# A change to a kernel

A Trainium2 kernel in raw Bass. Each change is traced through the code before it is run; then its result is given, and at the end why.

## The inputs

From the reference program:

~~~python
D_MODEL = 1024
BATCH = 1
SEQ = 256
DEPTH = 2
Q_BLOCK = 128
NEG_INF = -1e30
FORCE_SEL = 1e9
EPS = 1e-6
NSA_HEADS = 8
NSA_KV_GROUPS = 2
NSA_HPG = NSA_HEADS // NSA_KV_GROUPS
NSA_HEAD_DIM = 64
CMP_LEN = 32
CMP_STRIDE = 16
CMP_RATIO = CMP_LEN // CMP_STRIDE
CMP_HIDDEN = 128
SLC_BLOCK = 64
SLC_RATIO = SLC_BLOCK // CMP_STRIDE
SLC_TOPK = 16
SLC_LOCAL = 2
WINDOW = 512
MLA_HEADS = 8
MLA_Q_RANK = 256
MLA_KV_RANK = 128
MLA_NOPE_DIM = 64
MLA_ROPE_DIM = 32
MLA_QK_DIM = MLA_NOPE_DIM + MLA_ROPE_DIM
MLA_V_DIM = 64
ROPE_THETA = 10000.0
FOX_HEADS = 8
FOX_HEAD_DIM = 64
REL_BUCKETS = 32
REL_MAX_DIST = 128
N_BRANCHES = 3
N_GROUPS = 4
EXPERTS_PER_GROUP = 8
N_EXPERTS = N_GROUPS * EXPERTS_PER_GROUP
TOP_K_IN_GROUP = 2
EXPERT_DIM = 256
MOE_CHUNK = 128
NSA_Q_W = NSA_HEADS * NSA_HEAD_DIM
NSA_KV_W = 3 * 2 * NSA_KV_GROUPS * NSA_HEAD_DIM
NSA_G_W = 3 * NSA_HEADS
FOX_QKV_W = 3 * FOX_HEADS * FOX_HEAD_DIM
MERGE_W = N_BRANCHES * D_MODEL
D_IN = sum(IN_SPLITS)
~~~

The reference program's inputs, by name, type and shape:

~~~text
x: float32 [1, 256, 1024]
positions: int32 [1, 256]
rel_bias: float32 [32, 8]
norm_attn: float32 [2, 1024]
w_in: float32 [2, 1024, 6336]
b_merge: float32 [2, 3072]
cmp_pe: float32 [2, 32, 64]
cmp_k_w1: float32 [2, 2048, 128]
cmp_k_b1: float32 [2, 128]
cmp_k_w2: float32 [2, 128, 64]
cmp_v_w1: float32 [2, 2048, 128]
cmp_v_b1: float32 [2, 128]
cmp_v_w2: float32 [2, 128, 64]
mla_q_norm: float32 [2, 256]
mla_kv_norm: float32 [2, 128]
mla_w_uq: float32 [2, 256, 768]
mla_w_uk: float32 [2, 128, 512]
mla_w_uv: float32 [2, 128, 512]
fox_b_f: float32 [2, 8]
w_o_nsa: float32 [2, 512, 1024]
w_o_mla: float32 [2, 512, 1024]
w_o_fox: float32 [2, 512, 1024]
w_out: float32 [2, 1024, 1024]
norm_ffn: float32 [2, 1024]
moe_w_grp: float32 [2, 1024, 4]
moe_b_grp: float32 [2, 4]
moe_w_router: float32 [2, 1024, 32]
moe_b_router: float32 [2, 32]
moe_w_gate: float32 [2, 32, 1024, 256]
moe_w_up: float32 [2, 32, 1024, 256]
moe_w_down: float32 [2, 32, 256, 1024]
norm_final: float32 [1024]
~~~

## The kernel

This version passes the check below. Parts that the changes do not touch are left out, as marked.

~~~python
from contextlib import ExitStack
import numpy as np
import concourse.bass as bass
from concourse import mybir
from concourse.alu_op_type import AluOpType as ALU
F32 = mybir.dt.float32
I32 = mybir.dt.int32
U32 = mybir.dt.uint32
ACT = mybir.ActivationFunctionType
AX = mybir.AxisListType
ENG = mybir.EngineType
P = 128
D = 1024
T = 256
NT = T // P
DEPTH = 2
KD = D // P
EPS = 1e-6
BIG = 1e30
H = 8
DH = 64
NQ = H * DH
QK = 96
ROPE = 32
HALF = ROPE // 2
CMP = 16
NCMP = T // CMP - 1
HID = 128
NE = 32
NG = 4
F = 256
CAP = 32
NGRP = NE // 4
PASSES = T // CAP
SLOTS = 12
SLOT = 2048
ATT_LOADS = 36
LOADS = ATT_LOADS + 12 * NGRP
AHEAD = 5
TURNS = LOADS // SLOTS
assert LOADS % SLOTS == 0 and ATT_LOADS % SLOTS == 0
C_NQ, C_KC, C_KS, C_KW, C_G = 0, 512, 768, 1024, 1280
C_FQ, C_FK, C_FV, C_FF, C_MG = 1720, 2232, 2744, 3256, 3264
M_CQ, M_CKV, M_KR, M_FF, M_W = 24, 280, 408, 440, 448
L_MPA, L_MPB, L_NQ, L_KC, L_KS, L_KW, L_FQ, L_FK, L_FV, L_UQ, L_MRG, L_OUT = 0, 1, 2, 4, 5, 6, 7, 9, 11, 13, 14, 32
K_ID, K_TRI, K_ONES, K_STRICT, K_IOTA, K_HM, K_OK, K_MASK, K_INV, K_GRP, K_W = (
    0, 128, 256, 384, 512, 576, 584, 616, 872, 888, 920)
OH_W = 384
# ... lines 49 to 64 left out
    def onehot(dist, masked):
        n = np.maximum(dist, 0)
        ratio = np.log(np.maximum(n, 1).astype(np.float32) / np.float32(16)) / np.float32(np.log(8.0))
        large = 16 + (ratio.astype(np.float32) * np.float32(16)).astype(np.int32)
        b = np.where(n < 16, n, np.minimum(large, 31))
        o = np.zeros((33,) + dist.shape, np.float32)
        for i in range(32):
            o[i] = (b == i) & ~masked
        o[32] = masked
        return o
# ... lines 75 to 81 left out
class Chain:
    def __init__(self, eng, sem):
        self.eng, self.sem, self.n = eng, sem, 0
    def __call__(self, ins):
        ins.then_inc(self.sem, 1)
        self.n += 1
        return self.n
    def sync(self, n=None):
        self.eng.wait_ge(self.sem, self.n if n is None else n)
def bc(ap, shape):
    while len(ap.shape) < len(shape):
        ap = ap.unsqueeze(len(ap.shape))
    return ap.broadcast_to(list(shape))
def build(nc, A, out):
    with ExitStack() as ctx:
        program(nc, A, out, ctx)
def program(nc, A, out, ctx):
    def sb(name, shape, dt=F32):
        return ctx.enter_context(nc.sbuf_tensor(name, shape, dt))
    def sem(name):
        return ctx.enter_context(nc.semaphore(name))
    bank = [ctx.enter_context(nc.psum_tensor(f"bank{i}", [P, 512], F32)) for i in range(8)]
# ... lines 104 to 109 left out
    AW = 24448
    arena = sb("arena", [P, AW])
    ident = cst[:, K_ID:K_ID + P]
    table = nc.dram_tensor("bias_table", [H, P, OH_W], F32, kind="Internal").ap()
    def region(at, *dims):
        n = int(np.prod(dims))
        assert at + n <= AW, (at, n)
        v = arena[:, at:at + n]
        if len(dims) == 2:
            v = v.rearrange("p (a b) -> p a b", b=dims[1])
        if len(dims) == 3:
            v = v.rearrange("p (a b c) -> p a b c", b=dims[1], c=dims[2])
        if len(dims) == 4:
            v = v.rearrange("p (a b c d) -> p a b c d", b=dims[1], c=dims[2], d=dims[3])
        return v
    def tiny(at, *dims):
        n = int(np.prod(dims))
        v = small[:, at:at + n]
        assert at + n <= 700
        if len(dims) == 2:
            v = v.rearrange("p (a b) -> p a b", b=dims[1])
        if len(dims) == 3:
            v = v.rearrange("p (a b c) -> p a b c", b=dims[1], c=dims[2])
        return v
# ... lines 134 to 136 left out
    mixT = region(2048, KD, T)
# ... lines 138 to 159 left out
    uv = region(19840, NQ)
    oT = region(21376, 3, 4, T)
    cw1k = region(20352, 16, HID)
    kcp = region(23424, 2, 3, P)
# ... lines 164 to 170 left out
    mexp = region(15232, 4, T)
    mtmp = region(16768, 2, T)
    otmp = region(22400, 512)
    h2 = region(2048, NT, D)
# ... lines 175 to 177 left out
    XT = region(14848, 2, KD, P)
# ... lines 179 to 228 left out
    def csem(name):
        first[name] = sem(name)
        return first[name]
    s_small = csem("small_loaded")
    s_cw1 = csem("compress_w_loaded")
# ... lines 234 to 267 left out
    s_ln = csem("forget_softplus")
    s_gz = csem("gelu_exp_wanted")
    s_gexp = csem("gelu_exp")
    s_sx = csem("cmp_exp_wanted")
    s_sexp = csem("cmp_exp")
    s_pz = csem("pe_block_zeroed")
    s_lf = csem("log_forget_ready")
    s_fb = csem("cum_forget_psum")
    s_fbe = csem("cum_forget_read")
    s_hc = csem("hidden_psum")
    s_hid = csem("hidden_ready")
    s_kv = csem("compressed_psum")
    s_kcT = csem("compressed_ready")
    s_sc = csem("cmp_scores_psum")
    s_pc = csem("cmp_probs_ready")
    s_pct = csem("cmp_probsT_psum")
    s_pcT = csem("cmp_probsT_ready")
    s_oc = csem("cmp_out_psum")
    s_oce = csem("cmp_out_read")
    s_qk = csem("scores_psum")
    s_max = csem("scores_shifted")
    s_exp = csem("probs_ready")
    s_pt = csem("probsT_psum")
    s_ptd = csem("probsT_by_vector")
    s_pta = csem("probsT_by_scalar")
    s_pv = csem("values_summed")
    s_oe = csem("branch_out_read")
    s_ot = csem("outT_psum")
    s_oTe = csem("outT_read_by_vector")
    s_oTa = csem("outT_read_by_scalar")
    s_mg = csem("merge_psum")
    s_mge = csem("merge_exp")
    s_mgd = csem("merge_read")
    s_op = csem("out_projected")
    s_ope = csem("out_added")
    s_wr = csem("router_w_loaded")
    s_lg = csem("logits_psum")
    s_rx = csem("router_exp_wanted")
    s_rxe = csem("router_exp")
    s_sel = csem("selected")
    s_rk = csem("ranks_psum")
    s_S = csem("selection_ready")
    s_sw = csem("weighted_selection")
    s_st = csem("selectionT_psum")
    s_std = csem("selectionT_read_by_vector")
    s_sta = csem("selectionT_read_by_scalar")
    s_yz = csem("zeros_ready")
    s_xg = csem("gathered_psum")
    s_xge = csem("gathered_read")
    s_gu = csem("gate_up_psum")
    s_ge = csem("gate_exp")
    s_hd = csem("expert_hidden")
    s_hdt = csem("expert_hiddenT_psum")
    s_hde = csem("expert_hiddenT_ready")
    s_y = csem("expert_out_psum")
    s_ye = csem("expert_out_read")
    s_dc2 = csem("vector_loop_steps")
    s_scat = csem("group_scattered")
    s_acc = csem("experts_summed")
    s_acd = csem("sum_read_by_vector")
    s_aca = csem("sum_read_by_scalar")
# ... lines 329 to 337 left out
    ALL = [ENG.DVE, ENG.Activation, ENG.PE, ENG.Pool, ENG.SP]
    def w_in_cols(layer, c0, n):
        return A["w_in"][layer].rearrange("(p k) c -> p k c", k=KD)[:, :, c0:c0 + n]
    def slot_cols(n, w):
        return ring[:, n % SLOTS, 0:KD * w].rearrange("p (k c) -> p k c", k=KD)
    def attention_load(sp, layer, n):
        done = landed[n % SLOTS]
        def whole(src, w=256):
            sp.dma_start(slot_cols(n, w), src).then_inc(done, 16)
        if n == L_MPA:
            whole(w_in_cols(layer, C_G, 256))
        elif n == L_MPB:
            sp.dma_start(slot_cols(n, 192)[:, :, 0:184], w_in_cols(layer, C_G + 256, 184)).then_inc(done, 16)
            sp.dma_start(slot_cols(n, 192)[:, :, 184:192], w_in_cols(layer, C_FF, 8)).then_inc(s_mpb, 16)
        elif n in (L_NQ, L_NQ + 1):
            whole(w_in_cols(layer, C_NQ + 256 * (n - L_NQ), 256))
        elif n in (L_KC, L_KS, L_KW):
            whole(w_in_cols(layer, {L_KC: C_KC, L_KS: C_KS, L_KW: C_KW}[n], 256))
        elif n < L_UQ:
            b = {0: C_FQ, 1: C_FK, 2: C_FV}[(n - L_FQ) // 2]
            whole(w_in_cols(layer, b + 256 * ((n - L_FQ) % 2), 256))
        elif n == L_UQ:
            sp.dma_start(ring[:, n % SLOTS, 0:1536],
                         A["mla_w_uq"][layer].rearrange("(p j) c -> p (j c)", j=2)).then_inc(done, 16)
            sp.dma_start(ring[:, n % SLOTS, 1536:2048], A["mla_w_uk"][layer]).then_inc(s_uk, 16)
        elif n < L_OUT:
            half, i = divmod(n - L_MRG, 9)
            if 3 <= i < 6:
                w = A[("w_o_nsa", "w_o_mla", "w_o_fox")[i - 3]][layer].rearrange("(c p) n -> p c n", c=4)
                sp.dma_start(ring[:, n % SLOTS, :].rearrange("p (c n) -> p c n", c=4),
                             w[:, :, 512 * half:512 * half + 512]).then_inc(done, 16)
            else:
                q, b = i // 6, i % 3
                whole(w_in_cols(layer, C_MG + b * D + 512 * half + 256 * q, 256))
        else:
            i = n - L_OUT
            whole(A["w_out"][layer].rearrange("(k p) n -> p k n", k=KD)[:, :, 256 * i:256 * i + 256])
    def expert_load(sp, layer, e, i, slot, done):
        if i < 2:
            src = A["moe_w_gate" if i == 0 else "moe_w_up"][layer, e].rearrange("(p k) f -> p (k f)", k=KD)
        else:
            src = A["moe_w_down"][layer, e].rearrange("(p j) n -> p (j n)", j=2)
        sp.dma_start(slot, src).then_inc(done, 16)
    GROUP = [(e, m) for e in range(4) for m in (0, 1)] + [(e, 2) for e in range(4)]
# ... lines 382 to 392 left out
    with nc.Block() as block:
        @block.sync
        def _(sp):
            sp.dma_start(x[:, :, :], A["x"][0].rearrange("(t p) d -> p t d", p=P)).then_inc(u_ld, 16)
            sp.dma_start(cst[:, :], A["shape_c"]).then_inc(u_ld, 16)
            for n in range(AHEAD):
                attention_load(sp, 0, n)
        @block.gpsimd
        def _(pool):
            pool.memset(small[32:33, 0:H], -BIG).then_inc(u_ms, 1)
            pool.wait_ge(u_ms, 1)
            pool.memset(rexp, -0.5)
        @block.tensor
        def _(pe):
            pe.wait_ge(u_ld, 96)
            pe.wait_ge(u_ms, 1)
            pe.matmul(bank[0][0:H, 0:OH_W], rbe, ohs[:, 0:OH_W], start=True, stop=True).then_inc(u_pe, 1)
            for t in range(NT):
                for n in range(16):
                    c = OH_W + (t * 16 + n) * P
                    last = pe.matmul(bank[1][:, (t * 16 + n) * H:(t * 16 + n + 1) * H], ohs[:, c:c + P], rbe,
                                     start=True, stop=True)
            last.then_inc(u_pe, 1)
        @block.scalar
        def _(act):
            act.dma_start(small[0:32, 0:H], A["rel_bias"]).then_inc(u_ld, 16)
            for t in range(NT):
                act.dma_start(pos_i[:, t:t + 1], A["positions"][0, t * P:(t + 1) * P].rearrange("(p o) -> p o", o=1))\
                   .then_inc(u_ld, 16)
            act.dma_start(ohs, A["shape_oh"]).then_inc(u_ld, 16)
            act.wait_ge(u_cp, 1)
            act.dma_start(table, tabs.unsqueeze(1).broadcast_to([H, P, OH_W])).then_inc(u_tb, 16)
            act.wait_ge(u_sn, 1)
            act.activation(trig[:, :, :, :], ang[:, 4:6, :].rearrange("p a (t i) -> p a t i", t=NT), ACT.Sin)
        @block.vector
        def _(dve):
# ... lines 429 to 438 left out
            MAGIC = float(1.5 * 2 ** 23)
            TWO_PI = 2 * np.pi
            HI, MID = 6.28125, 0.0019340515136718750
            LO = float(TWO_PI - HI - MID)
# ... lines 443 to 467 left out
    def norm_scalar(act):
        for t in range(NT):
            act.activation(hA[:, t, :], x[:, t, :], ACT.Square, accum_out=ss[:, t:t + 1]).then_inc(s_ss, 1)
    def picked(t):
        return Ssel[:, t, 0:NGRP, :].rearrange("p i (e c) -> p (i e) c", e=4)
    def norm_pool(pool, g, use):
        pool.wait_ge(s_ss, NT * (use + 1))
        g(pool.tensor_scalar(ss[:, 2:4], ss[:, 0:2], 1.0 / D, EPS, ALU.mult, ALU.add))
        g.sync()
        pool.tensor_tensor(rstd[:, 0:2], ss[:, 2:4], rexp[:, 0:2], ALU.pow).then_inc(s_rstd, 1)
    def norm_vector(dve, use):
        dve.wait_ge(s_rstd, use + 1)
        for t in range(NT):
            dve.tensor_scalar(hA[:, t, :], x[:, t, :], rstd[:, t:t + 1], None, ALU.mult).then_inc(s_h, 1)
    def norm_tensor(pe, use):
        pe.wait_ge(s_h, NT * (use + 1))
        for r in range(4):
            for j in range(2):
                for t in range(NT):
                    last = pe.transpose(bank[r][:, j * T + t * P:j * T + t * P + P],
                                        hA[:, t, 2 * r + j::KD], ident)
            last.then_inc(s_ht, 1)
    def norm_ready(pe, k, use):
        pe.wait_ge(s_hTa if (k // 2) % 2 else s_hTd, 2 * use + k // 4 + 1)
    def norm_read_vector(dve, gain, use):
        for r in (0, 2):
            dve.wait_ge(s_ht, 4 * use + r + 1)
            dve.tensor_tensor(hT[:, 2 * r:2 * r + 2, :], bank[r][:, :].rearrange("p (j t) -> p j t", j=2),
                              bc(gain[:, 2 * r:2 * r + 2], [P, 2, T]), ALU.mult).then_inc(s_hTd, 1)
    def norm_read_scalar(act, gain, use):
        for r in (1, 3):
            act.wait_ge(s_ht, 4 * use + r + 1)
            for j in range(2):
                last = act.activation(hT[:, 2 * r + j, :], bank[r][:, j * T:(j + 1) * T], ACT.Copy,
                                      scale=gain[:, 2 * r + j:2 * r + j + 1])
            last.then_inc(s_hTa, 1)
    JOBS = L_UQ
    UNITS = 16
    FOX, MLA, SLC, WIN = range(4)
    def jobs_read(pe, n):
        pe.wait_ge(s_eva if n % 2 else s_evd, n // 2 + 1)
    def score_cols(u, t, half):
        return (u // 2) * 8 + t * 4 + (u % 2) * 2 + half
    def seg(t):
        return (0, P) if t == 0 else (P, P + T)
    with nc.Fori(0, DEPTH) as layer:
        def ring_wait(eng, n):
            eng.wait_ge(landed[n % SLOTS], (layer * TURNS + (n // SLOTS + 1)) * 16)
        with nc.Block() as block:
            @block.sync
            def _(sp):
# ... lines 519 to 521 left out
                for n in range(SLOTS, ATT_LOADS + SLOTS):
# ... lines 523 to 528 left out
                    elif m < L_OUT:
                        half, i = divmod(m - L_MRG, 9)
                        sp.wait_ge(s_mg, 12 * half + (4 if i < 3 else 10) + i % 3)
                    else:
                        sp.wait_ge(s_op, m - L_OUT + 1)
# ... lines 534 to 539 left out
                    if m == L_UQ:
                        sp.wait_ge(u_tb, 16)
                        sp.wait_ge(s_max, 4)
                        sp.dma_start(bias8, bass.AP(table.tensor, P - 1, [[OH_W - 1, P], [P * OH_W, H], [1, T]]))\
                          .then_inc(s_bias, 16)
# ... lines 545 to 560 left out
            def _(pe):
# ... lines 562 to 564 left out
                pe.transpose(bank[4][:, 32:48], stage_pe[0:16, :], ident[0:16, 0:16]).then_inc(s_prep, 1)
                def columns(dst, weight):
                    for k in range(KD):
                        last = pe.matmul(dst, weight(k), hT[:, k, :], start=(k == 0), stop=(k == KD - 1))
                    return last
                def rows(dst, t, weight):
                    for k in range(KD):
                        last = pe.matmul(dst, hT[:, k, t * P:(t + 1) * P], weight(k),
                                         start=(k == 0), stop=(k == KD - 1))
                    return last
                for n in range(JOBS):
                    ring_wait(pe, n)
                    if n == L_MPB:
                        pe.wait_ge(s_mpb, (layer + 1) * 16)
# ... lines 579 to 591 left out
                    for a in range(2):
                        if n in (L_NQ, L_NQ + 1, L_KC) or L_FQ <= n < L_FV:
                            last = columns(b[:, a, :], lambda k: w[:, k, a * P:(a + 1) * P])
                        elif n in (L_KS, L_KW):
                            if a == 0:
                                last = columns(b[:, 0, :], lambda k: w[:, k, 0:P])
                            else:
                                for t in range(NT):
                                    last = rows(b[:, 1, t * P:(t + 1) * P], t, lambda k: w[:, k, P:2 * P])
                        else:
                            wide = 192 if n == L_MPB else 256
                            last = rows(b[:, a, 0:wide], a, lambda k: w[:, k, 0:wide])
                    last.then_inc(s_proj, 1)
                pe.wait_ge(s_cw1, 32)
                pe.wait_ge(s_evd, L_KC // 2 + 1)
                for kv, w in enumerate((cw1k, cw1v)):
                    dst = bank[4][:, 64 * kv:64 * kv + 45].rearrange("p (g n) -> p g n", g=3)
                    for m in range(16):
# ... lines 610 to 625 left out
                pe.matmul(bank[7][:, 64:128], hvr, w2v, start=True, stop=True).then_inc(s_kv, 1)
                ring_wait(pe, L_UQ)
                pe.wait_ge(s_uk, (layer + 1) * 16)
                pe.wait_ge(s_latT, 2)
# ... lines 630 to 632 left out
                for i in range(4):
                    t, hf = divmod(i, 2)
                    for j in range(2):
                        last = pe.matmul(bank[i][:, 0:384], cqT[:, j, t * P:(t + 1) * P],
# ... lines 637 to 691 left out
                def operands(u):
                    br, c = divmod(u, 4)
                    for half in range(2):
                        r = slice(DH * half, DH * half + DH)
                        h = 2 * c + half
                        if br == FOX:
                            yield half, fqT[r, c, :], fkT[r, c, :], [fv[:, t, DH * h:DH * h + DH] for t in range(NT)]
                        elif br == MLA:
                            yield half, mqT[0:QK, h, :], mkT[0:QK, h, :], [mv[:, t, DH * h:DH * h + DH] for t in range(NT)]
                        else:
                            g = slice(DH * (c // 2), DH * (c // 2) + DH)
                            yield half, nqT[r, c, :], nkT[br - SLC][r, c // 2, :], [nv[:, t, br - SLC, g] for t in range(NT)]
                def scores(u):
                    if u >= 2:
                        pe.wait_ge(s_max, u - 1)
                    for t in range(NT):
                        for half, q, k, _v in operands(u):
                            lo, hi = seg(t)
                            last = pe.matmul(bank[2 * (u % 2) + half][:, lo:hi], q[:, t * P:(t + 1) * P],
                                             k[:, 0:hi - lo], start=True, stop=True)
                    last.then_inc(s_qk, 1)
                def turn(u):
                    pe.wait_ge(s_exp, u + 1)
                    if u:
                        pe.wait_ge(s_ptd, u)
                        pe.wait_ge(s_pta, u)
                    for half in range(2):
                        for i in range(3):
                            last = pe.transpose(bank[4 + half][:, i * P:(i + 1) * P],
                                                prob[:, u % 2, half, i * P:(i + 1) * P], ident)
                        last.then_inc(s_pt, 1)
                def values(u):
                    pe.wait_ge(s_ptd, u + 1)
                    pe.wait_ge(s_pta, u + 1)
                    g = u // 2
                    if u % 2 == 0 and g >= 2:
                        pe.wait_ge(s_oe, g - 1)
                    o = bank[6 + g % 2][:, :].rearrange("p (t i d) -> p t i d", t=NT, i=4)
                    for half, _q, _k, v in operands(u):
                        i = (u % 2) * 2 + half
                        pt = probT[:, u % 2, half, :]
                        pe.matmul(o[:, 0, i, :], pt[:, 0:P], v[0], start=True, stop=True)
                        pe.matmul(o[:, 1, i, :], pt[:, P:2 * P], v[0], start=True, stop=False)
                        last = pe.matmul(o[:, 1, i, :], pt[:, 2 * P:3 * P], v[1], start=False, stop=True)
                    last.then_inc(s_pv, 1)
                pe.wait_ge(s_mqte, 4)
                pe.wait_ge(s_fbe, 4)
                pe.wait_ge(s_oce, 2)
                scores(0)
                scores(1)
                for u in range(UNITS):
                    if u + 2 < UNITS:
                        scores(u + 2)
                    turn(u)
                    if u >= 1:
                        values(u - 1)
                values(UNITS - 1)
                pe.wait_ge(s_oe, 8)
                for i in range(6):
                    src = (on_, om_, of_)[i // 2]
                    for a in range(2):
                        c = 2 * (i % 2) + a
                        for t in range(NT):
                            last = pe.transpose(bank[i][:, (a * NT + t) * P:(a * NT + t + 1) * P],
                                                src[:, t, c * P:(c + 1) * P], ident)
                    last.then_inc(s_ot, 1)
                pe.wait_ge(s_oTe, 3)
                pe.wait_ge(s_oTa, 3)
                for q in range(24):
                    m, b = divmod(q, 3)
                    half = m // 4
                    lo, lm = L_MRG + 9 * half + 3 + b, L_MRG + 9 * half + 6 * ((m // 2) % 2) + b
                    if m % 4 == 0:
                        ring_wait(pe, lo)
                    if m % 2 == 0:
                        ring_wait(pe, lm)
                    if q >= 4:
                        pe.wait_ge(s_mgd, q - 3)
                    wm = slot_cols(lm, 256)
                    wo = ring[:, lo % SLOTS, :].rearrange("p (c n) -> p c n", c=4)
                    columns(bank[q % 4][:, 0:T], lambda k: wm[:, k, (m % 2) * P:(m % 2 + 1) * P])
                    for c in range(4):
                        last = pe.matmul(bank[q % 4][:, T:2 * T], wo[:, c, (m % 4) * P:(m % 4 + 1) * P],
                                         oT[:, b, c, :], start=(c == 0), stop=(c == 3))
                    last.then_inc(s_mg, 1)
                pe.wait_ge(s_mgd, 24)
                for i in range(4):
                    ring_wait(pe, L_OUT + i)
                    w = slot_cols(L_OUT + i, 256)
                    for t in range(NT):
                        for k in range(KD):
                            last = pe.matmul(bank[4 + i][:, t * T:(t + 1) * T], mixT[:, k, t * P:(t + 1) * P],
                                             w[:, k, :], start=(k == 0), stop=(k == KD - 1))
                    last.then_inc(s_op, 1)
            @block.scalar
            def _(act):
                s = Chain(act, s_ach)
                norm_scalar(act)
                small_loads = [
                    (g_att, A["norm_attn"][layer].rearrange("(p k) -> p k", k=KD)),
                    (g_ffn, A["norm_ffn"][layer].rearrange("(p k) -> p k", k=KD)),
                    (g_q, A["mla_q_norm"][layer].rearrange("(p k) -> p k", k=2)),
                    (g_kv, A["mla_kv_norm"][layer].rearrange("(p k) -> p k", k=1)),
                    (b1[:, 0:1], A["cmp_k_b1"][layer].rearrange("(p k) -> p k", k=1)),
                    (b1[:, 1:2], A["cmp_v_b1"][layer].rearrange("(p k) -> p k", k=1)),
                    (bf, A["fox_b_f"][layer].partition_broadcast(P)),
                    (stage_b[0:24, :], A["b_merge"][layer].rearrange("(c p) -> c p", p=P)),
                    (stage_pe[0:16, :], A["cmp_pe"][layer].rearrange("(m a) d -> m (a d)", a=2)),
                ]
                for dst, src in small_loads:
                    act.dma_start(dst, src).then_inc(s_small, 16)
                act.dma_start(cw1k, A["cmp_k_w1"][layer].rearrange("(m p) h -> p m h", p=P), max_dma_last_dim=512).then_inc(s_cw1, 16)
                act.dma_start(cw1v, A["cmp_v_w1"][layer].rearrange("(m p) h -> p m h", p=P), max_dma_last_dim=512).then_inc(s_cw1, 16)
# ... lines 805 to 810 left out
                def read(n, dst, src):
                    act.wait_ge(s_proj, n + 1)
                    act.activation(dst, src, ACT.Copy).then_inc(s_eva, 1)
                two = lambda b: b[:, :].rearrange("p (a c) -> p a c", a=2)
                read(1, mp[:, :, 256:448], two(bank[1])[:, :, 0:192])
                act.wait_ge(s_evd, 1)
                act.wait_ge(s_eva, 1)
                for t in range(NT):
                    act.activation(of_[:, t, 0:256], mp[:, t, M_CQ:M_CKV], ACT.Square,
                                   accum_out=ss[:, 4 + t:5 + t]).then_inc(s_lss, 1)
                    act.activation(of_[:, t, 256:384], mp[:, t, M_CKV:M_KR], ACT.Square,
                                   accum_out=ss[:, 6 + t:7 + t]).then_inc(s_lss, 1)
                read(3, nqT[:, 2:4, :], two(bank[3]))
                act.activation(ng, mp[:, :, 0:24], ACT.Exp, scale=-1.0).then_inc(s_gx, 1)
                act.wait_ge(s_z, 1)
# ... lines 826 to 829 left out
                for g in range(2):
                    for half in range(2):
                        act.activation(nkT[0][DH * half:DH * half + DH, g, :], bank[1][DH * g:DH * g + DH, 0:T], ACT.Copy)
                act.activation(nv[:, :, 0, :], two(bank[1])[:, 1, :].rearrange("p (t d) -> p t d", t=NT), ACT.Copy)\
                   .then_inc(s_eva, 1)
                read(7, fqT[:, 0:2, :], two(bank[3]))
                read(9, fkT[:, 0:2, :], two(bank[1]))
                read(11, fv[:, :, 0:256], two(bank[3]))
                act.wait_ge(s_gz, 1)
                act.activation(cmpt[:, 2, :], cmpt[:, 1, :], ACT.Exp, scale=-2 * 0.7978845608028654)\
# ... lines 840 to 843 left out
                act.activation(mkT[DH:QK, :, :], bank[6][0:ROPE, T:2 * T].unsqueeze(1).broadcast_to([ROPE, H, T]),
                               ACT.Copy).then_inc(s_kr, 1)
                for i in range(4):
                    act.wait_ge(s_mk, i + 1)
                    act.activation(mkT[0:DH, 2 * i:2 * i + 2, :],
                                   bank[5 + i % 2][0:DH, :].rearrange("p (a t) -> p a t", a=2), ACT.Copy)\
                       .then_inc(s_mke, 1)
                for t in range(NT):
                    act.wait_ge(s_mv, t + 1)
                    act.activation(mv[:, t, :], bank[(4, 7)[t]][:, :], ACT.Copy).then_inc(s_mve, 1)
                act.wait_ge(s_sx, 1)
                act.activation(pc, pc, ACT.Exp, scale=0.125).then_inc(s_sexp, 1)
                for i in range(4):
                    act.wait_ge(s_mqt, i + 1)
                    act.activation(mqT[0:QK, 2 * i:2 * i + 2, :],
                                   bank[i][0:QK, :].rearrange("p (a t) -> p a t", a=2), ACT.Copy)\
                       .then_inc(s_mqte, 1)
                for u in range(UNITS + 1):
                    if u < UNITS:
                        scale = QK ** -0.5 if u // 4 == MLA else DH ** -0.5
                        act.wait_ge(s_max, u + 1)
                        for half in range(2):
                            for t in range(NT):
                                lo, hi = seg(t)
                                c = score_cols(u, t, half)
                                pr = prob[:, u % 2, half, lo:hi]
                                last = act.activation(pr, pr, ACT.Exp, scale=scale, bias=mx[:, c:c + 1],
                                                      accum_out=sm[:, c:c + 1])
                        last.then_inc(s_exp, 1)
                    if u >= 1:
                        act.wait_ge(s_pt, 2 * u)
                        if u >= 3:
                            act.wait_ge(s_pv, u - 2)
                        act.activation(probT[:, (u - 1) % 2, 1, :], bank[5][:, 0:384], ACT.Copy)\
                           .then_inc(s_pta, 1)
                for i in (1, 3, 5):
                    act.wait_ge(s_ot, i + 1)
                    act.activation(oT[:, i // 2, 2:4, :], two(bank[i]), ACT.Copy).then_inc(s_oTa, 1)
                for q in range(24):
                    m, b = divmod(q, 3)
                    act.wait_ge(s_mg, q + 1)
                    if q >= 4:
                        act.wait_ge(s_mgd, q - 3)
                    act.activation(mexp[:, q % 4, :], bank[q % 4][:, 0:T], ACT.Exp, scale=-1.0,
                                   bias=nbm[:, b * KD + m:b * KD + m + 1]).then_inc(s_mge, 1)
            @block.vector
            def _(dve):
                s = Chain(dve, s_dch)
                two = lambda b: b[:, :].rearrange("p (a c) -> p a c", a=2)
                norm_vector(dve, 0)
                dve.wait_ge(s_small, 9 * 16)
                norm_read_vector(dve, g_att, 0)
                dve.wait_ge(s_prep, 1)
                dve.wait_ge(s_pz, 1)
                dve.tensor_scalar(nbm, bank[4][:, 0:24], -1.0, None, ALU.mult)
                for kv in range(2):
                    last = dve.tensor_copy(kcp[:, kv, 2, 0:16], bank[4][:, 32:48])
                s(last)
                def read(n, dst, src):
                    dve.wait_ge(s_proj, n + 1)
                    dve.tensor_copy(dst, src).then_inc(s_evd, 1)
                read(0, mp[:, :, 0:256], two(bank[0]))
                read(2, nqT[:, 0:2, :], two(bank[2]))
                dve.wait_ge(s_eva, 1)
                z = lft[:, 0, :].rearrange("p (t h) -> p t h", t=NT)
                s(dve.tensor_tensor(z, mp[:, :, M_FF:M_W], bf.unsqueeze(1).broadcast_to([P, NT, H]), ALU.add))
                s.sync()
                s(dve.tensor_scalar(lft[:, 2, :], lft[:, 0, :], -1.0, None, ALU.mult))
                s.sync()
                dve.tensor_tensor(lft[:, 1, :], lft[:, 0, :], lft[:, 2, :], ALU.max).then_inc(s_z, 1)
                dve.wait_ge(s_lrstd, 2)
# ... lines 915 to 919 left out
                prod = [krt[:, i, :].rearrange("p (t c) -> p t c", t=NT) for i in range(4)]
                for i, (a, b) in enumerate(((k1, cos), (k2, sin), (k1, sin), (k2, cos))):
                    s(dve.tensor_tensor(prod[i], a, b, ALU.mult))
                s.sync()
# ... lines 924 to 926 left out
                for par in range(2):
                    for g in range(2):
                        last = dve.tensor_copy(kcp[DH * par:DH * par + DH, :, g, :],
                                               two(bank[L_KC % 4])[DH * g:DH * g + DH, :, par::2])
                last.then_inc(s_evd, 1)
                dve.wait_ge(s_gx, 1)
# ... lines 933 to 941 left out
                for g in range(2):
                    for half in range(2):
                        dve.tensor_copy(nkT[1][DH * half:DH * half + DH, g, :], bank[2][DH * g:DH * g + DH, 0:T])
                dve.tensor_copy(nv[:, :, 1, :], two(bank[2])[:, 1, :].rearrange("p (t d) -> p t d", t=NT))\
                   .then_inc(s_evd, 1)
                read(8, fqT[:, 2:4, :], two(bank[0]))
                read(10, fkT[:, 2:4, :], two(bank[2]))
                read(12, fv[:, :, 256:512], two(bank[0]))
                Z, Q, E = cmpt[:, 0, :], cmpt[:, 1, :], cmpt[:, 2, :]
                Zb = Z.rearrange("p (v g n) -> p v g n", v=2, g=2)
# ... lines 952 to 967 left out
                dve.wait_ge(s_latp, 1)
                dve.tensor_tensor(cqT, two(bank[5]), bc(g_q, [P, 2, T]), ALU.mult).then_inc(s_latT, 1)
                dve.tensor_scalar(ckvT, bank[6][:, 0:T], g_kv, None, ALU.mult).then_inc(s_latT, 1)
                dve.wait_ge(s_gexp, 1)
# ... lines 972 to 985 left out
                for i in range(4):
                    t, hf = divmod(i, 2)
                    dve.wait_ge(s_mq, i + 1)
                    s(dve.tensor_copy(qtm[:, t, 384 * hf:384 * hf + 384], bank[i][:, 0:384]))
                s.sync()
                qv = qtm.rearrange("p t (h d) -> p t h d", h=H)
                prod = [qrt[:, i, :].rearrange("p (t h c) -> p t h c", t=NT, h=H) for i in range(4)]
                for i, (lo, tr) in enumerate(((DH, 0), (DH + HALF, 1), (DH, 1), (DH + HALF, 0))):
                    for t in range(NT):
                        s(dve.tensor_tensor(prod[i][:, t], qv[:, t, :, lo:lo + HALF],
                                            trig[:, tr, t, :].unsqueeze(1).broadcast_to([P, H, HALF]), ALU.mult))
                s.sync()
# ... lines 998 to 1031 left out
                for i in range(4):
                    dve.wait_ge(s_fb, i + 1)
                    b = two(bank[(4, 7)[i % 2]])
                    mask = cst[:, K_MASK:K_MASK + T].unsqueeze(1).broadcast_to([P, 2, T])
                    dve.scalar_tensor_tensor(out=bias8[:, 2 * i:2 * i + 2, :], in0=b, scalar=-8.0, in1=mask,
# ... lines 1037 to 1046 left out
                def shifted(u):
                    br, c = divmod(u, 4)
                    dve.wait_ge(s_qk, u + 1)
                    if u == 0:
# ... lines 1051 to 1055 left out
                    for half in range(2):
                        h = 2 * c + half
                        for t in range(NT):
                            lo, hi = seg(t)
                            if br == MLA:
                                b = cst[:, K_MASK + P * (1 - t):K_MASK + T]
                            elif t == 1:
                                b = bias8[:, h, :]
                            else:
                                b = bias0[:, h, :] if br == FOX else bias8[:, h, P:T]
                            col = score_cols(u, t, half)
                            last = dve.tensor_tensor_reduce(
                                out=prob[:, u % 2, half, lo:hi], in0=bank[2 * (u % 2) + half][:, lo:hi], in1=b,
                                scale=1.0, scalar=-3e38, op0=ALU.add, op1=ALU.max, accum_out=mx[:, col:col + 1])
                            s(last)
                    s.sync()
                    m = mx[:, 8 * (u // 2):8 * (u // 2) + 8].rearrange("p (t v s) -> p t v s", t=NT, s=2)[:, :, u % 2, :]
                    scale = QK ** -0.5 if br == MLA else DH ** -0.5
                    dve.tensor_scalar(m, m, -scale, None, ALU.mult).then_inc(s_max, 1)
                def read_out(g):
                    br, gg = divmod(g, 2)
                    dve.wait_ge(s_pv, 2 * g + 2)
                    r = coef[:, 8 * g:8 * g + 8]
                    s(dve.reciprocal(r, sm[:, 8 * g:8 * g + 8]))
                    s.sync()
                    if br >= SLC:
                        for t in range(NT):
                            rt = r[:, 4 * t:4 * t + 4].rearrange("p (c s) -> p c s", s=2)
                            s(dve.tensor_tensor(rt, rt, gates[:, t, 2 * gg:2 * gg + 2, :, br - SLC + 1], ALU.mult))
                        s.sync()
                    o = bank[6 + g % 2][:, :].rearrange("p (a d) -> p a d", d=DH)
                    acc = (of_, om_, on_, on_)[br][:, :, 256 * gg:256 * gg + 256]
                    if br < SLC:
                        dst = acc.rearrange("p t (i d) -> p t i d", d=DH)
                        for t in range(NT):
                            last = dve.tensor_tensor(dst[:, t], o[:, 4 * t:4 * t + 4, :],
                                                     bc(r[:, 4 * t:4 * t + 4], [P, 4, DH]), ALU.mult)
                        last.then_inc(s_oe, 1)
                    else:
                        s(dve.tensor_tensor(otmp.rearrange("p (a d) -> p a d", d=DH), o, bc(r, [P, 8, DH]), ALU.mult))
                        s.sync()
                        dve.tensor_tensor(acc, acc, otmp.rearrange("p (t c) -> p t c", t=NT), ALU.add)\
                           .then_inc(s_oe, 1)
                        dve.wait_ge(s_oe, g + 1)
                for u in range(UNITS + 2):
                    if u < UNITS:
                        shifted(u)
                    if 1 <= u <= UNITS:
                        dve.wait_ge(s_pt, 2 * u - 1)
                        if u >= 3:
                            dve.wait_ge(s_pv, u - 2)
                        dve.tensor_copy(probT[:, (u - 1) % 2, 0, :], bank[4][:, 0:384]).then_inc(s_ptd, 1)
                    if u >= 3 and u % 2 == 1:
                        read_out((u - 3) // 2)
                for i in (0, 2, 4):
                    dve.wait_ge(s_ot, i + 1)
                    dve.tensor_copy(oT[:, i // 2, 0:2, :], two(bank[i])).then_inc(s_oTe, 1)
                for q in range(24):
                    m, b = divmod(q, 3)
                    e = mexp[:, q % 4, :]
                    dve.wait_ge(s_mge, q + 1)
                    s(dve.tensor_scalar(e, e, 1.0, None, ALU.add))
                    s.sync()
                    s(dve.reciprocal(e, e))
                    s.sync()
                    if b == 0:
                        dve.tensor_tensor(mixT[:, m, :], e, bank[q % 4][:, T:2 * T], ALU.mult).then_inc(s_mgd, 1)
                    else:
                        s(dve.tensor_tensor(mtmp[:, q % 2, :], e, bank[q % 4][:, T:2 * T], ALU.mult))
                        s.sync()
                        dve.wait_ge(s_mgd, q)
                        dve.tensor_tensor(mixT[:, m, :], mixT[:, m, :], mtmp[:, q % 2, :], ALU.add).then_inc(s_mgd, 1)
                for i in range(4):
                    dve.wait_ge(s_op, i + 1)
                    xi = x[:, :, 256 * i:256 * i + 256]
                    dve.tensor_tensor(xi, xi, two(bank[4 + i]), ALU.add)
        with nc.Block() as block:
            def got(eng, j, slot):
                eng.wait_ge(landed[slot], (layer * TURNS + j + (ATT_LOADS // SLOTS + 1)) * 16)
            @block.sync
            def _(sp):
                sp.dma_start(wrt[:, :, 0:NG], A["moe_w_grp"][layer].rearrange("(p k) g -> p k g", k=KD)).then_inc(s_wr, 16)
                sp.dma_start(wrt[:, :, NG:], A["moe_w_router"][layer].rearrange("(p k) g -> p k g", k=KD)).then_inc(s_wr, 16)
                sp.dma_start(rb[:, 0:NG], A["moe_b_grp"][layer].partition_broadcast(P)).then_inc(s_wr, 16)
                sp.dma_start(rb[:, NG:], A["moe_b_router"][layer].partition_broadcast(P)).then_inc(s_wr, 16)
                with sp.Fori(0, NGRP - 1) as j:
                    for i, (e, m) in enumerate(GROUP):
                        if i == 0:
                            sp.wait_ge(s_gu, j + 1)
                        if i == 8:
                            sp.wait_ge(s_y, j * 2 + 2)
                        expert_load(sp, layer, j * 4 + (4 + e), m, ring[:, i, :], landed[i])
                with sp.If(layer < DEPTH - 1):
                    sp.wait_ge(s_gu, NGRP)
                    for n in range(AHEAD):
                        attention_load(sp, DEPTH - 1, n)
            @block.gpsimd
            def _(pool):
                g = Chain(pool, s_gc2)
                norm_pool(pool, g, 1)
                pool.wait_ge(s_rstd, 2)
                g(pool.memset(Ssel[:, :, NGRP, :], 0.0))
                g.sync()
                g(pool.memset(STw[:, 0, :], 0.0))
                g.sync()
                pool.memset(ysb, 0.0).then_inc(s_yz, 1)
                for t in range(NT):
                    pool.wait_ge(s_S, t + 1)
                    pool.tensor_tensor(Sw[:, t], picked(t), bc(Wsel[:, t, :], [P, NE, CAP]), ALU.mult).then_inc(s_sw, 1)
            @block.tensor
            def _(pe):
# ... lines 1167 to 1187 left out
                def gather(sel):
                    for half in range(2):
                        b = bank[7 - half]
                        for a in range(4):
                            for t in range(NT):
                                last = pe.matmul(b[:, a * P:(a + 1) * P], h2[:, t, 4 * half + a::KD], sel(t),
                                                 start=(t == 0), stop=(t == NT - 1))
                        last.then_inc(s_xg, 1)
                pe.wait_ge(s_S, 2)
                gather(lambda t: Ssel[:, t, 0, :])
                for i in range(4):
                    t, r = divmod(i, 2)
                    pe.wait_ge(s_sw, t + 1)
                    if i >= 2:
                        pe.wait_ge(s_std if i % 2 == 0 else s_sta, (i - 2) // 2 + 1)
                    for a in range(4):
                        last = pe.transpose(bank[4 + i % 2][:, a * P:(a + 1) * P],
# ... lines 1205 to 1209 left out
                def scatter(q, rhs):
                    for m in range(KD):
                        last = pe.matmul(bank[m // 2][:, (m % 2) * T:(m % 2 + 1) * T], ysb[:, q, m * P:(m + 1) * P], rhs,
                                         start=False, stop=False, skip_group_check=True)
                    return last
                with pe.Fori(0, NGRP // 2) as j:
                    for q in range(2):
# ... lines 1217 to 1227 left out
                        pe.wait_ge(s_ye, j * 4 + 2 * q)
                        gather(lambda t: Ssel[:, t, j * 2 + (q + 1), :])
                        pe.wait_ge(s_hd, j * 2 + (q + 1))
                        for a in range(2):
# ... lines 1232 to 1257 left out
            def _(act):
# ... lines 1259 to 1264 left out
                for i in (1, 3):
                    t, r = divmod(i, 2)
                    act.wait_ge(s_st, i + 1)
                    act.activation(STw[:, 1 + 4 * r:5 + 4 * r, t * P:(t + 1) * P],
                                   bank[5][:, :].rearrange("p (a c) -> p a c", a=4), ACT.Copy).then_inc(s_sta, 1)
                act.wait_ge(s_yz, 1)
                with act.Fori(0, NGRP // 2) as j:
# ... lines 1272 to 1365 left out
                def gathered(half, q):
                    dve.tensor_tensor(XT[:, q, 4 * half:4 * half + 4, :], bank[7 - half][:, :].rearrange("p (a c) -> p a c", a=4),
                                      bc(g_ffn[:, 4 * half:4 * half + 4], [P, 4, P]), ALU.mult).then_inc(s_xge, 1)
# ... lines 1369 to 1404 left out
        with nc.If(over > 0):
            (o_sel, o_xg, o_xge, o_gu, o_ge, o_hd, o_hdt, o_hde, o_y, o_ye, o_st, o_wt, o_wte, o_sum) = s_o
            over_sems = range(s_ow.num, s_o[-1].num + 1)
            XO = XT[:, 0, :, 0:CAP]
# ... lines 1409 to 1411 left out
                    def _(dve):
                        dve.tensor_scalar(Rk, Rk, -float(CAP), None, ALU.add)
# ... lines 1414 to 1416 left out
                        def _(sp):
                            for i in range(3):
                                expert_load(sp, layer, ex, i, ovw[:, i, :], s_ow)
# ... lines 1420 to 1452 left out
                        def _(act):
                            act.wait_ge(o_gu, 1)
                            act.activation(hid[0:CAP, 0, :], bank[1][0:CAP, 0:F], ACT.Exp, scale=-1.0).then_inc(o_ge, 1)
                            for n in range(2):
                                act.wait_ge(o_y, n + 1)
                                act.activation(ysb[0:CAP, 0, 512 * n:512 * n + 512], bank[3 + n][0:CAP, :], ACT.Copy)\
                                   .then_inc(o_ye, 1)
# ... lines 1460 to 1504 left out
        def _(sp):
            sp.dma_start(gfin, A["norm_final"].partition_broadcast(P)).then_inc(f_ld, 16)
            for t in range(NT):
                sp.wait_ge(f_o, t + 1)
                sp.dma_start(out[0, t * P:(t + 1) * P, :], hA[:, t, :]).then_inc(stored, 16)
            sp.wait_ge(stored, 16 * NT)
        @block.scalar
        def _(act):
            for t in range(NT):
                act.activation(hA[:, t, :], x[:, t, :], ACT.Square, accum_out=ss[:, t:t + 1]).then_inc(f_ss, 1)
        @block.gpsimd
        def _(pool):
            g = Chain(pool, f_st)
            pool.wait_ge(f_ss, NT)
            g(pool.tensor_scalar(ss[:, 2:4], ss[:, 0:2], 1.0 / D, EPS, ALU.mult, ALU.add))
            g.sync()
            pool.tensor_tensor(rstd[:, 0:2], ss[:, 2:4], rexp[:, 0:2], ALU.pow).then_inc(f_rs, 1)
        @block.vector
        def _(dve):
            dve.wait_ge(f_rs, 1)
            dve.wait_ge(f_ld, 16)
            for t in range(NT):
                dve.scalar_tensor_tensor(out=hA[:, t, :], in0=x[:, t, :], scalar=rstd[:, t:t + 1], in1=gfin,
                                         op0=ALU.mult, op1=ALU.mult).then_inc(f_o, 1)
_INS = ["x", "positions", "rel_bias", "norm_attn", "w_in", "b_merge", "cmp_pe", "cmp_k_w1", "cmp_k_b1", "cmp_k_w2",
# ... lines 1530 to 1532 left out
def kernel(**inputs):
# ... lines 1534 to 1538 left out
    for name, a in [(n, inputs[n]) for n in _INS] + [("shape_c", consts[0]), ("shape_oh", consts[1])]:
        a = np.ascontiguousarray(a)
        arrays[f"in_{name}"] = a
        aps[name] = nc.dram_tensor(f"in_{name}", a.shape, mybir.dt.from_np(a.dtype), kind="ExternalInput").ap()
    out = nc.dram_tensor("out_0", (1, T, D), F32, kind="ExternalOutput").ap()
# ... lines 1544 to 1547 left out
~~~

## The check

Each version is built for the chip and then run in the instruction-level simulator with its race detector on. The run must end, and the outputs must be finite and agree with the reference within bounds. A version can fail by a data race, a semaphore race, a deadlock, NaN or inf, wrong values, a read of memory that it has not written, or a refusal by the build. The simulator fills memory that was never written with NaN and refuses most reads of bytes that still belong to an earlier tile.

## Change 1, to the kernel above

~~~diff
--- before.py
+++ after.py
@@ -295,6 +295,7 @@
     s_ot = csem("outT_psum")
     s_oTe = csem("outT_read_by_vector")
     s_oTa = csem("outT_read_by_scalar")
+    s_mgl = csem("merge_logits_psum")
     s_mg = csem("merge_psum")
     s_mge = csem("merge_exp")
     s_mgd = csem("merge_read")
@@ -737,41 +738,66 @@
                 pe.wait_ge(s_mqte, 4)
                 pe.wait_ge(s_fbe, 4)
                 pe.wait_ge(s_oce, 2)
+                def merge_loads(q):
+                    m, b = divmod(q, 3)
+                    return L_MRG + 9 * (m // 4) + 3 + b, L_MRG + 9 * (m // 4) + 6 * ((m // 2) % 2) + b
+                def gate_logits(q):
+                    m, lm = q // 3, merge_loads(q)[1]
+                    if m % 2 == 0:
+                        ring_wait(pe, lm)
+                    wm = slot_cols(lm, 256)
+                    columns(bank[q % 4][:, 0:T], lambda k: wm[:, k, (m % 2) * P:(m % 2 + 1) * P]).then_inc(s_mgl, 1)
                 scores(0)
                 scores(1)
                 for u in range(UNITS):
                     if u + 2 < UNITS:
                         scores(u + 2)
+                    if u == UNITS - 2:
+                        pe.wait_ge(s_max, UNITS - 1)
+                        gate_logits(0)
                     turn(u)
                     if u >= 1:
                         values(u - 1)
+                    if u == UNITS - 2:
+                        gate_logits(1)
+                pe.wait_ge(s_max, UNITS)
+                gate_logits(2)
                 values(UNITS - 1)
-                pe.wait_ge(s_oe, 8)
-                for i in range(6):
+                gate_logits(3)
+                for n, i in enumerate((2, 3, 4, 5, 0, 1)):
                     src = (on_, om_, of_)[i // 2]
+                    if n == 0:
+                        pe.wait_ge(s_ptd, UNITS)
+                    elif n == 1:
+                        pe.wait_ge(s_pta, UNITS)
+                    elif n == 2:
+                        pe.wait_ge(s_oe, 7)
+                    elif n == 3:
+                        pe.wait_ge(s_oTe, 1)
+                    elif n == 4:
+                        pe.wait_ge(s_oTa, 1)
+                        pe.wait_ge(s_oe, 8)
+                    else:
+                        pe.wait_ge(s_oTe, 2)
                     for a in range(2):
                         c = 2 * (i % 2) + a
                         for t in range(NT):
-                            last = pe.transpose(bank[i][:, (a * NT + t) * P:(a * NT + t + 1) * P],
+                            last = pe.transpose(bank[4 + n % 3][:, (a * NT + t) * P:(a * NT + t + 1) * P],
                                                 src[:, t, c * P:(c + 1) * P], ident)
                     last.then_inc(s_ot, 1)
                 pe.wait_ge(s_oTe, 3)
                 pe.wait_ge(s_oTa, 3)
                 for q in range(24):
                     m, b = divmod(q, 3)
-                    half = m // 4
-                    lo, lm = L_MRG + 9 * half + 3 + b, L_MRG + 9 * half + 6 * ((m // 2) % 2) + b
+                    lo = merge_loads(q)[0]
                     if m % 4 == 0:
                         ring_wait(pe, lo)
-                    if m % 2 == 0:
-                        ring_wait(pe, lm)
                     if q >= 4:
                         pe.wait_ge(s_mgd, q - 3)
-                    wm = slot_cols(lm, 256)
+                        gate_logits(q)
                     wo = ring[:, lo % SLOTS, :].rearrange("p (c n) -> p c n", c=4)
-                    columns(bank[q % 4][:, 0:T], lambda k: wm[:, k, (m % 2) * P:(m % 2 + 1) * P])
                     for c in range(4):
-                        last = pe.matmul(bank[q % 4][:, T:2 * T], wo[:, c, (m % 4) * P:(m % 4 + 1) * P],
+                        last = pe.matmul(bank[4 + q % 4][:, 0:T], wo[:, c, (m % 4) * P:(m % 4 + 1) * P],
                                          oT[:, b, c, :], start=(c == 0), stop=(c == 3))
                     last.then_inc(s_mg, 1)
                 pe.wait_ge(s_mgd, 24)
@@ -876,12 +902,12 @@
                             act.wait_ge(s_pv, u - 2)
                         act.activation(probT[:, (u - 1) % 2, 1, :], bank[5][:, 0:384], ACT.Copy)\
                            .then_inc(s_pta, 1)
-                for i in (1, 3, 5):
-                    act.wait_ge(s_ot, i + 1)
-                    act.activation(oT[:, i // 2, 2:4, :], two(bank[i]), ACT.Copy).then_inc(s_oTa, 1)
+                for n, i in ((1, 3), (3, 5), (5, 1)):
+                    act.wait_ge(s_ot, n + 1)
+                    act.activation(oT[:, i // 2, 2:4, :], two(bank[4 + n % 3]), ACT.Copy).then_inc(s_oTa, 1)
                 for q in range(24):
                     m, b = divmod(q, 3)
-                    act.wait_ge(s_mg, q + 1)
+                    act.wait_ge(s_mgl, q + 1)
                     if q >= 4:
                         act.wait_ge(s_mgd, q - 3)
                     act.activation(mexp[:, q % 4, :], bank[q % 4][:, 0:T], ACT.Exp, scale=-1.0,
@@ -1107,9 +1133,9 @@
                         dve.tensor_copy(probT[:, (u - 1) % 2, 0, :], bank[4][:, 0:384]).then_inc(s_ptd, 1)
                     if u >= 3 and u % 2 == 1:
                         read_out((u - 3) // 2)
-                for i in (0, 2, 4):
-                    dve.wait_ge(s_ot, i + 1)
-                    dve.tensor_copy(oT[:, i // 2, 0:2, :], two(bank[i])).then_inc(s_oTe, 1)
+                for n, i in ((0, 2), (2, 4), (4, 0)):
+                    dve.wait_ge(s_ot, n + 1)
+                    dve.tensor_copy(oT[:, i // 2, 0:2, :], two(bank[4 + n % 3])).then_inc(s_oTe, 1)
                 for q in range(24):
                     m, b = divmod(q, 3)
                     e = mexp[:, q % 4, :]
@@ -1118,10 +1144,11 @@
                     s.sync()
                     s(dve.reciprocal(e, e))
                     s.sync()
+                    dve.wait_ge(s_mg, q + 1)
                     if b == 0:
-                        dve.tensor_tensor(mixT[:, m, :], e, bank[q % 4][:, T:2 * T], ALU.mult).then_inc(s_mgd, 1)
+                        dve.tensor_tensor(mixT[:, m, :], e, bank[4 + q % 4][:, 0:T], ALU.mult).then_inc(s_mgd, 1)
                     else:
-                        s(dve.tensor_tensor(mtmp[:, q % 2, :], e, bank[q % 4][:, T:2 * T], ALU.mult))
+                        s(dve.tensor_tensor(mtmp[:, q % 2, :], e, bank[4 + q % 4][:, 0:T], ALU.mult))
                         s.sync()
                         dve.wait_ge(s_mgd, q)
                         dve.tensor_tensor(mixT[:, m, :], mixT[:, m, :], mtmp[:, q % 2, :], ALU.add).then_inc(s_mgd, 1)
~~~

### Trace

1. The hunks, in order.
- New semaphore `s_mgl`, made through `csem`.
- TensorE: `gate_logits(q)` writes `bank[q % 4][:, 0:T]` from ring slot `lm` and increments `s_mgl`. Calls 0 to 3 move into the attention tail.
- TensorE: the six output transposes run in order (2, 3, 4, 5, 0, 1) into `bank[4 + n % 3]`, with new waits on `s_ptd`, `s_pta`, `s_oe`, `s_oTe`, `s_oTa`.
- TensorE: the branch projection moves to `bank[4 + q % 4][:, 0:T]`.
- ScalarE: `oT` copies read `bank[4 + n % 3]`; the Exp into `mexp` waits on `s_mgl` instead of `s_mg`.
- VectorE: `oT` copies read `bank[4 + n % 3]`; the products wait on `s_mg` and read `bank[4 + q % 4]`.

2. Banks 0 to 3 in the tail. `scores(u)` writes `bank[2 * (u % 2) + half]`, read by `shifted(u)`, which ends in `s_max` = u + 1. Unit 14 uses banks 0, 1; unit 15 uses banks 2, 3. `gate_logits(0)` and `(1)` follow `wait_ge(s_max, 15)`; `(2)` and `(3)` follow `wait_ge(s_max, 16)`. The `s_max` increment comes after `s.sync()` on the reduces, so the bank reads are complete. Both waits close it.

3. Can the early `ring_wait` hang? For q = 0, 1, 2, `lm` = 14, 15, 16 (slots 2, 3, 4); q = 3 has m = 1, `lm` = 14 again, no wait. Loads 14 to 16 replace projection loads 2 to 4, whose waits are left out, so their issue point cannot be confirmed. The printed stop `sp.wait_ge(s_max, 4)` is met at unit 3, long before unit 14. No printed wait makes a cycle.

4. Slot release. SyncE frees a slot with `s_mg` ≥ 12·half + (4 or 10) + i % 3. Load 14 (slot 2) is last read by `gate_logits(3)`; `s_mg` = 4 comes from the projection of q = 3, issued later. The Trainium skill (PSUM — Partial Sum Buffer) states that matmuls start and complete in program order, so the gate reads are done by then. For q ≥ 4 `gate_logits(q)` precedes the projection of q likewise; load 20 (i = 6) is last read at q = 9, released at 10.

5. Transposes, bank by bank.
- n = 0: bank 4, source `om_`. `s_ptd` ≥ 16 covers the last VectorE copy out of bank 4. `om_` is written by `read_out(2)`, `(3)`, earlier on VectorE; TensorE also passed `s_oe` ≥ 5 in `values(12)` (g = 6).
- n = 1: bank 5, `s_pta` ≥ 16.
- n = 2: bank 6, last read by `read_out(6)`; `s_oe` ≥ 7.
- n = 3: bank 4, read by VectorE at n = 0; `s_oTe` ≥ 1.
- n = 4: bank 5, read by ScalarE at n = 1; `s_oTa` ≥ 1, and `on_` complete at `s_oe` ≥ 8.
- n = 5: bank 6, read by VectorE at n = 2; `s_oTe` ≥ 2.
The destinations match: i = 2, 3 fill `oT[:, 1]`, i = 4, 5 fill `oT[:, 2]`, i = 0, 1 fill `oT[:, 0]`.

6. Does an earlier `oT` write hit live arena data? `oT` spans words 21376 to 24448; `otmp` is 22400 to 22912, inside `oT[:, 1, 0:2, :]` (21376 + 1024 = 22400). That piece is written by VectorE at n = 0, after its loop. `read_out(7)` ends with `dve.wait_ge(s_oe, g + 1)` = 8, after the add that reads `otmp`. ScalarE at n = 1 writes 22912 to 23424, clear of `otmp`, and no longer behind `s_oe` ≥ 8. Other tenants of that range are defined in lines left out. At n = 3 it writes 23936 onward, over `kcp`, behind `s_oTe` ≥ 1; `kcp` belongs to the compression phase.

7. When does the Exp into `mexp` now run? Before the change it waited on `s_mg` ≥ q + 1, behind `s_oe` ≥ 8, `s_oTe` ≥ 3 and `s_oTa` ≥ 3. Now `s_mgl` = 4 is reached in the tail, so for q = 0 to 3 the wait is already met. ScalarE first passes `wait_ge(s_ot, 6)`, which follows n = 5, behind `s_oe` ≥ 8 and `s_oTe` ≥ 2. All six transposes have completed, so `on_`, `om_`, `of_`, `prob`, `probT` are dead. `mexp` (15232 to 16256) does not overlap `oT`. The one VectorE operation possibly still in flight is the copy of bank 5 into `oT[:, 0, 0:2]`, while ScalarE reads bank 6 and then bank 0. No shared bytes or bank.

8. Merge loop, bank `4 + q % 4`. q = 0 to 2 write banks 4 to 6 after `s_oTe` ≥ 3, `s_oTa` ≥ 3; q = 3 writes bank 7, last read by `read_out(7)`, covered by `s_oe` ≥ 8. q = 4: `s_mgd` ≥ 1 means VectorE has read bank 4 for q = 0, and it had waited on `s_mge` ≥ 1, so ScalarE has read bank 0. For b ≠ 0 the bank read is followed by `s.sync()` before the add that increments `s_mgd`. q = 23: banks 3 and 7 need `s_mgd` ≥ 20. ScalarE rewrites `mexp[:, q % 4]` behind `s_mgd` ≥ q − 3, unchanged. The output projection into banks 4 to 7 sits behind `s_mgd` ≥ 24.

9. Deadlock in the transposes? VectorE reaches its `oT` copies only after `read_out(7)`, which needs `s_pv` ≥ 16; `values(15)` is issued before the transposes. n = 3 waits for the VectorE copy n = 0, which needs `s_ot` ≥ 1, already given. `gate_logits(0)` before `turn(14)` needs `shifted(14)`, which needs `s_qk` ≥ 15, issued at u = 12, and comes on VectorE after the u = 13 steps (`s_pt` ≥ 25, `s_pv` ≥ 12), all issued by u = 13. `s_max` ≥ 16 needs the u = 14 step, `s_pt` ≥ 27, given by `turn(13)`. No cycle.

10. Semaphore counts. `s_mgl` gets 4 + 20 = 24 single increments from TensorE alone, each on a group's last matmul; `s_mg` still 24; `s_ot` 6. Waits are absolute, so `s_mgl` must be cleared between layers. It is made by `csem` between `s_oTa` and `s_mg`, which registers it in `first`; the clearing lines are left out. One more semaphore is small growth. `mixT` (2048 to 4096) is first written by VectorE behind `s_mg` ≥ 1, as late as before.

11. Operands. `gate_logits` uses the same slices as the removed `columns` call, each group opening with `start=(k == 0)` in a bank that holds no other open group. Each VectorE product has one PSUM input.

12. Weighing. No printed line gives a certain fault. The riskiest new access is the Exp into `mexp` for q = 0 to 3, freed from `s_mg`; it is closed by `act.wait_ge(s_ot, n + 1)` at n = 5. The open points are the unseen arena tenants under the earlier ScalarE `oT` write and the unseen clearing of `s_mgl`. The version is expected to pass, with a data race as the next most likely outcome.

Verdict before the run: it passes the check (chance of passing: 77 in 100).

### Result

The version passed the check.

## Why change 1 passed

A near version failed with a data race:

~~~text
PsumBankConflict: PSUM bank conflict (core 0): PE WRITE(bank0) and the earlier Activation READ(bank0) both use PSUM bank 0, partitions 0-31, and nothing orders them: the earlier instruction is Activation instruction #141 and engine PE is only synchronized with Activation instructions through #140.
Prior Instruction I-1889 : ACT Activation wait:S[merge_logits_psum]>=1 out=[dt.float32@arena_set+15232:[[24448, 128], [1, 256]]] in=[dt.float32@bank0_set:[[512, 128], [1, 256]], dt.float32@small_set+22:[[700, 128], [1, 1]], -1, 0] func=ActivationFunctionType.Exp  update:S[merge_exp]++1
[cut]
~~~

From that version to this one:

~~~diff
--- before.py
+++ after.py
@@ -798,5 +798,5 @@
                     wo = ring[:, lo % SLOTS, :].rearrange("p (c n) -> p c n", c=4)
                     for c in range(4):
-                        last = pe.matmul(bank[q % 4][:, T:2 * T], wo[:, c, (m % 4) * P:(m % 4 + 1) * P],
+                        last = pe.matmul(bank[4 + q % 4][:, 0:T], wo[:, c, (m % 4) * P:(m % 4 + 1) * P],
                                          oT[:, b, c, :], start=(c == 0), stop=(c == 3))
                     last.then_inc(s_mg, 1)
@@ -1147,7 +1147,7 @@
                     dve.wait_ge(s_mg, q + 1)
                     if b == 0:
-                        dve.tensor_tensor(mixT[:, m, :], e, bank[q % 4][:, T:2 * T], ALU.mult).then_inc(s_mgd, 1)
+                        dve.tensor_tensor(mixT[:, m, :], e, bank[4 + q % 4][:, 0:T], ALU.mult).then_inc(s_mgd, 1)
                     else:
-                        s(dve.tensor_tensor(mtmp[:, q % 2, :], e, bank[q % 4][:, T:2 * T], ALU.mult))
+                        s(dve.tensor_tensor(mtmp[:, q % 2, :], e, bank[4 + q % 4][:, 0:T], ALU.mult))
                         s.sync()
                         dve.wait_ge(s_mgd, q)
~~~

The change lets ScalarE start the Exp on `s_mgl`, which fires after the gate logits alone. ScalarE therefore reads `bank[q % 4][:, 0:T]` while TensorE may be running the projection of the same q. What keeps this right is the projection's destination, `bank[4 + q % 4][:, 0:T]`, a bank that ScalarE does not read in the merge loop.

The near version kept `bank[q % 4][:, T:2 * T]`. At q = 0 TensorE's last wait on ScalarE is `pe.wait_ge(s_oTa, 3)`, which covers the `oT` copy just before the Exp. This fits the message: synchronized through #140, while the Exp on `merge_logits_psum`>=1 into `arena_set+15232` (`mexp`) is #141. The printed text names only a PE write to `bank0`; it is that projection, because the next other TensorE write to bank 0, `gate_logits(4)`, sits behind `s_mgd` ≥ 1, which follows the Exp through `s_mge` ≥ 1.

The rule comes from the message and from the Trainium skill (PSUM — Partial Sum Buffer): two engines on one bank and quadrant collide even on disjoint columns. The original kernel shared the bank safely because `act.wait_ge(s_mg, q + 1)` held the Exp until the projection had completed. Reuse of banks 0 to 3 at q ≥ 4 is closed by `pe.wait_ge(s_mgd, q - 3)`. A run on the chip: not run.

The trace in hindsight. Step 8 decided it by tracing the projection in `bank[4 + q % 4]` and reuse behind `s_mgd`. It never stated that this move keeps TensorE off the bank the Exp reads. Step 12 named the right instruction but examined its `mexp` write, not its read of bank 0.

Step 9 is right in "`s_max` ≥ 16 needs the u = 14 step, `s_pt` ≥ 27, given by `turn(13)`": `turn(13)` needs `s_pta` ≥ 13 and yields `s_pt` 27 and 28, so the number holds; 

Steps 3, 6 and 10 rested on left-out lines. The pass settles them for the simulator: no hang on the early `ring_wait`, no race reported under the earlier `oT` write or on `s_mgl` across layers.

To carry over. When a PSUM reader's wait moves to an earlier semaphore, list every TensorE write issued between the new and the old increment, and check that none lands in the same bank and quadrant, disjoint columns included.
